# A change to a kernel

A Trainium2 kernel in raw Bass. Each change is traced through the code before it is run; then its result is given, and at the end why.

## The inputs

From the reference program:

~~~python
D_MODEL = 1024
BATCH = 1
SEQ = 128
DEPTH = 1
DEC_BATCH = 1
DEC_SEQ = 1024
PAST_LEN = 128
GRID_W = 64
D_FOURIER = 512
N_FOURIER_GROUPS = 8
FOURIER_GROUP = D_FOURIER // N_FOURIER_GROUPS
D_RWKV = D_MODEL - D_FOURIER
HEAD_SIZE = 64
N_RWKV_HEADS = D_RWKV // HEAD_SIZE
DECAY_LORA = 64
ICLR_LORA = 64
GATE_LORA = 128
D_RWKV_IN = 3 * D_RWKV + 2 * DECAY_LORA + 2 * ICLR_LORA + GATE_LORA
D_IN = D_FOURIER + D_RWKV_IN
D_FF = 2816
N_MOD = 9
RMS_EPS = 1e-6
GN_EPS = 64e-5
kernel_name = 'hybrid_fnet_rwkv7_diffusion_step'
_drawn_inputs = setup_inputs
def setup_inputs(seed: int = 0) -> dict:
    key = jax.random.key(seed)
    ks = jax.random.split(key, 32)
    f32 = jnp.float32
    def nrm(k, shape, s):
        return jax.random.normal(k, shape, f32) * s
    def unif(k, shape, lo, hi):
        return jax.random.uniform(k, shape, f32, lo, hi)
    L = DEPTH
    st_shape = (DEC_BATCH, DEPTH, N_RWKV_HEADS, HEAD_SIZE, HEAD_SIZE)
    return {
        'x_prompt': nrm(ks[0], (BATCH, SEQ, D_MODEL), 1.0),
        'x_sample': nrm(ks[1], (DEC_BATCH, DEC_SEQ, D_MODEL), 1.0),
        'state_fwd': nrm(ks[2], st_shape, 0.5),
        'state_bwd': nrm(ks[3], st_shape, 0.5),
        'c': nrm(ks[4], (DEC_BATCH, D_MODEL), 1.0),
        'c_ctx': nrm(ks[5], (D_MODEL,), 1.0),
        'w_mod': nrm(ks[6], (L, D_MODEL, N_MOD * D_MODEL), 0.5 * D_MODEL ** -0.5),
        'b_mod': nrm(ks[7], (L, N_MOD * D_MODEL), 0.02),
        'norm_g': 1.0 + nrm(ks[8], (L, 3, D_MODEL), 0.05),
        'ffn_w_gate': nrm(ks[9], (L, 2, D_MODEL, D_FF), D_MODEL ** -0.5),
        'ffn_w_up': nrm(ks[10], (L, 2, D_MODEL, D_FF), D_MODEL ** -0.5),
        'ffn_w_down': nrm(ks[11], (L, 2, D_FF, D_MODEL), D_FF ** -0.5),
        'w_in': nrm(ks[12], (L, D_MODEL, D_IN), D_MODEL ** -0.5),
        'shift_mu': unif(ks[13], (L, D_RWKV_IN), 0.2, 0.8),
        'decay_w0': unif(ks[14], (L, 2, D_RWKV), -6.0, -1.0),
        'decay_w2': nrm(ks[15], (L, 2, DECAY_LORA, D_RWKV), 0.5 * DECAY_LORA ** -0.5),
        'iclr_a0': nrm(ks[16], (L, 2, D_RWKV), 0.1),
        'iclr_a2': nrm(ks[17], (L, 2, ICLR_LORA, D_RWKV), 0.5 * ICLR_LORA ** -0.5),
        'gate_g2': nrm(ks[18], (L, GATE_LORA, D_RWKV), GATE_LORA ** -0.5),
        'k_k': 0.85 + nrm(ks[19], (L, D_RWKV), 0.05),
        'k_a': 1.0 + nrm(ks[20], (L, D_RWKV), 0.05),
        'r_k': nrm(ks[21], (L, D_RWKV), 0.1),
        'ln_x_w': 1.0 + nrm(ks[22], (L, D_RWKV), 0.05),
        'ln_x_b': nrm(ks[23], (L, D_RWKV), 0.02),
        'w_out': nrm(ks[24], (L, D_MODEL, D_MODEL), D_MODEL ** -0.5),
        'final_norm': 1.0 + nrm(ks[25], (D_MODEL,), 0.05),
    }
def setup_inputs(seed=0):
    import zlib
    import numpy as np
    out = dict(_drawn_inputs(seed))
    spreads = {}
    factors = {'state_fwd': 8.0, 'state_bwd': 8.0, 'ln_x_w': 8.0, 'ln_x_b': 34.479}
    for name, (base, spread) in spreads.items():
        noise = np.random.default_rng([zlib.crc32(name.encode()), seed]).standard_normal(out[name].shape)
        drawn = base * np.exp(spread * noise) if base else spread * noise
        out[name] = jnp.asarray(drawn.astype(out[name].dtype))
    for name, factor in factors.items():
        out[name] = (out[name] * factor).astype(out[name].dtype)
    return out
~~~

## The kernel

This version passes the check below. Parts that the changes do not touch are left out, as marked.

~~~python
from collections import namedtuple
from contextlib import ExitStack
from itertools import count
import numpy as np
import concourse.bass as bass
from concourse import mybir
ALU = mybir.AluOpType
ACT = mybir.ActivationFunctionType
F32 = mybir.dt.float32
F32R = mybir.dt.float32r
BF16 = mybir.dt.bfloat16
P = 128
D = 1024
KD = D // P
TS = 1024
TP = 128
T = TS + TP
NT = T // P
NC = 3
CW = T // NC
# ... lines 21 to 26 left out
NP = DH // P
HS = 64
NCH = T // HS
SCH = TS // HS
# ... lines 31 to 66 left out
        self.sem, self.names, self.n = sem, list(names), 0
# ... lines 68 to 73 left out
    def wait(self, eng, name):
        eng.wait_ge(self.sem, self.count[name])
# ... lines 76 to 99 left out
def keep_clock(pe, sb, out, columns, n=1):
    for _ in range(n):
        pe.matmul(out[:, 0:columns], sb["cst"][:, C_ID:C_ID + P], sb["cst"][:, 0:columns], start=True, stop=True)
# ... lines 103 to 109 left out
def open_stage(nc, io, sb):
    W = NMOD // 3
    with Stage(nc) as st, nc.psum_tensor("op_ps0", [P, 8, 512], F32) as ps, \
# ... lines 113 to 120 left out
        x_in, w_in = [st.sem(f"x_in{t}") for t in range(NT)], [st.sem(f"w_in{n}") for n in range(W)]
        c_zero = st.sem("c_zero")
        pe_t = Steps(st.sem("pe_s"), ["prm", "bias"] + [f"x{n}" for n in range(2 * NT)] +
                     [f"{name}{j}" for j in range(W) for name in ("sum", "turn")])
        dve_t = Steps(st.sem("dve_s"), ["prm", "bias"] + [f"x{n}" for n in range(0, 2 * NT, 2)] + ["c"] +
                      [name for j in range(W) for name in [f"sum{j}"] + [f"quad{j}_{q}" for q in range(4)] + [f"mod{j}"]] +
                      ["b", "sc", "g", "h"])
# ... lines 128 to 134 left out
        with st.block() as block:
            @block.sync
            def _(sp):
# ... lines 138 to 141 left out
                for j in range(W):
                    sp.dma_start(w[:, j, :, :], wsrc[:, :, j * D:(j + 1) * D]).then_inc(w_in[j], 16)
# ... lines 144 to 171 left out
            def _(pe):
# ... lines 173 to 190 left out
                for j in range(W):
                    pe.wait_ge(w_in[j], 16)
# ... lines 193 to 259 left out
class Modulation:
    COLS, BLOCKS = 768, 8
    def __init__(self, st, io, sb, tmp, ps):
        flat = tmp.rearrange("p a t -> p (a t)")
        self.sb, self.ps, self.w = sb, ps[:, 0:2 * self.COLS // P], flat[:, 0:self.COLS]
        self.acc = flat[:, self.COLS:3 * self.COLS].rearrange("p (s n) -> p s n", s=2)
        self.src = io["w_mod"].rearrange("l (k p) n -> p (l k) n", p=P)
        self.w_in, self.used, self.summed, self.kept = st.sem("mod_in"), st.sem("mod_used"), st.sem("mod_summed"), st.sem("mod_kept")
        self.steps = Steps(st.sem("mod_fix"), ["b", "sc", "g", "h"])
    def load(self, act, g, k):
# ... lines 270 to 273 left out
        act.dma_start(self.w, self.src[:, k, bass.ds(g * self.COLS + (NMOD // 3 * D - self.COLS), self.COLS)]).then_inc(self.w_in, 16)
    def slice(self, dve, g, k, vectors=(0, 1)):
        for s in vectors:
            if s == vectors[0]:
                dve.wait_ge(self.w_in, g * (16 * KD) + (16 * (k + 1) - 16 * KD))
# ... lines 279 to 296 left out
    def keep(self, dve, g):
        dve.wait_ge(self.summed, g - 1)
        n = self.COLS // P
        dve.tensor_scalar(self.sb["mod"][:, bass.ds(g * n + (NMOD // 3 * KD - 2 * n), n), :],
# ... lines 301 to 306 left out
        self.sb, self.order, self.ring, self.acc, self.ps = sb, order, ring, acc, ps
# ... lines 308 to 310 left out
        self.pe_t = Steps(st.sem("stat_pe"), [f"sum{c}" for c in range(NC)])
        self.act_t = Steps(st.sem("stat_act"), [f"sq{c}_{k}" for c, k in order] + ["root"])
        self.dve_t = Steps(st.sem("stat_dve"), [f"acc{c}_{k}" for c, k in rest] + ["mean", "inv"])
# ... lines 314 to 342 left out
class Norm:
    def __init__(self, st, sb, i, h_hi, h_lo, nrm, wide, ps, banks):
        self.sb, self.i, self.h_hi, self.h_lo, self.nrm, self.wide, self.ps, self.banks = sb, i, h_hi, h_lo, nrm, wide, ps, banks
        names = lambda name, c: [f"{name}{c}_{k}" for k in range(KD)]
        self.pe_t = Steps(st.sem("norm_pe"), [f"wide{c}" for c in range(NC)])
        self.act_t = Steps(st.sem("norm_act"), [x for c in range(NC) for x in names("hi", c)])
        self.dve_t = Steps(st.sem("norm_dve"), [f"wide{c}" for c in range(NC)] + [x for c in range(NC) for x in self.chunk(c)])
# ... lines 350 to 358 left out
    def ready(self, eng, c):
# ... lines 360 to 389 left out
    def dve_chunk(self, dve, c, behind={}):
        def lower(k):
            self.act_t.wait(dve, f"hi{c}_{k}")
            for s, a, b in parts(c):
                cols = slice(c * CW + a, c * CW + b)
                last = dve.scalar_tensor_tensor(self.h_lo[:, k, cols], self.temp(c, k)[:, a:b],
                                                self.shift(k, s), self.h_hi[:, k, cols].bitcast(F32), ALU.add, ALU.subtract)
# ... lines 397 to 411 left out
def ffn_stage(nc, io, sb, f, h_hi, h_lo):
# ... lines 413 to 415 left out
    with Stage(nc) as st, nc.psum_tensor(f"ff_ps{f}", [P, 8, 512], F32) as ps, \
# ... lines 417 to 432 left out
        def unit_src(g, u):
            if u in (D0, D1):
                return io["ffn_w_down"][0, f, bass.ds((g * 2 + (u - D0)) * P, P), :]
            src = io["ffn_w_gate"] if u in (G0, G1) else io["ffn_w_up"]
            m = u // 2
            return src[0, f].rearrange("(k p) n -> p k n", p=P)[:, :, bass.ds((g * 2 + m) * P, P)]
        def unit_dst(t, u, slot):
            return t[:, slot, :] if u in (D0, D1) else t[:, slot, :].rearrange("p (k n) -> p k n", k=KD)
        with st.block() as block:
# ... lines 442 to 456 left out
            def _(pe):
                def group(g, first, last_one=False, rest=None):
                    if first:
                        norm.pe(pe)
                    for t in range(TILES):
                        c, m = t // 2, t % 2
                        cols = slice(c * CW, (c + 1) * CW)
                        for which, base, free, done in ((G0, 0, gate_free, gate_done), (U0, 2, up_free, up_done)):
# ... lines 465 to 468 left out
                            for k in range(KD):
# ... lines 470 to 472 left out
                                last = mm3(pe, ps[:, base + t % 2, 0:CW], w_hi[:, u, ks], w_lo[:, u, ks],
                                           h_hi[:, k, cols], h_lo[:, k, cols], k == 0, k == KD - 1)
# ... lines 475 to 477 left out
                    for n in range(DOWNS):
# ... lines 479 to 484 left out
                        for m in range(2):
                            os = slice(o * P, (o + 1) * P)
                            cols = slice(c * CW, (c + 1) * CW)
                            last = mm3(pe, ps[:, 4 + n % DB, 0:CW], w_hi[:, D0 + m, os], w_lo[:, D0 + m, os],
                                       hid_hi[:, m, cols], hid_lo[:, m, cols], m == 0, m == 1)
# ... lines 490 to 560 left out
            def _(dve):
# ... lines 562 to 611 left out
                norm.ready(dve, NC - 1)
# ... lines 613 to 632 left out
def project_stage(nc, io, sb, h_hi, h_lo, zd, u):
    RAW = 2
    with Stage(nc) as st, nc.psum_tensor("pj_ps", [P, 8, 512], F32) as ps, \
# ... lines 636 to 644 left out
        wsrc = io["w_in"][0].rearrange("(k p) n -> p k n", p=P)
# ... lines 646 to 649 left out
        def load(sp, i, slot):
            col = (i + NU) * P if not isinstance(i, int) or i < NZ else (i - NZ) * P
            sp.dma_start(raw[:, slot, :].rearrange("p (k n) -> p k n", k=KD), wsrc[:, :, bass.ds(col, P)])\
              .then_inc(raw_in[slot], 16)
        with st.block() as block:
            @block.sync
            def _(sp):
                def store(i, b):
                    sp.wait_ge(shifted, i + 1)
                    dst = zd[bass.ds(i, 1), :, :].rearrange("a p t -> p (a t)")
                    sp.dma_start(dst, zo[:, b, :]).then_inc(z_out[b], 16)
# ... lines 661 to 678 left out
            def _(pe):
                def chunk(i, b, c, first=False):
                    cols = slice(c * CW, (c + 1) * CW)
# ... lines 682 to 684 left out
                    for k in range(KD):
# ... lines 686 to 688 left out
                        last = mm3(pe, ps[:, 4 * b + c, 0:CW], w_hi[:, b, ks], w_lo[:, b, ks],
                                   h_hi[:, k, cols], h_lo[:, k, cols], k == 0, k == KD - 1)
# ... lines 691 to 737 left out
            def _(dve):
# ... lines 739 to 752 left out
                def z_tile(i, b, stored):
                    m = mu[:, bass.ds(i, 1), :].rearrange("p a j -> p (a j)")
# ... lines 755 to 765 left out
                    for n, (dst, src, j) in enumerate(adds):
                        dve.wait_ge(own, i * ADDS + (n + 1))
                        ins = dve.scalar_tensor_tensor(dst, src, m[:, j:j + 1], dst, ALU.mult, ALU.add)
# ... lines 769 to 788 left out
def fourier_stage(nc, io, sb, u, md, xd, rw, zd, cleared):
    H = TS // 2
    HT = H // P
    with Stage(nc) as st, nc.psum_tensor("fo_ps", [P, 8, 512], F32) as ps, \
# ... lines 793 to 802 left out
        pe_t = Steps(st.sem("pe_s"), ["p0", "p1", "h"] + TOK + ["prompt", "mid"] + [f"{n}{j}" for j in range(NP) for n in "SC"])
        dve_t = Steps(st.sem("dve_s"), ["zero", "first", "e", "o"] + [n for n in TOK if n[0] == "e"] + ["mid"] +
                      [f"{n}{j}" for j in range(NP) for n in ("plus", "minus")])
        act_t = Steps(st.sem("act_s"), ["p0", "p1", "h"] + [n for n in TOK if n[0] == "o"] + ["prompt"] +
                      [f"S{j}" for j in range(NP)])
        with st.block() as block:
            @block.sync
            def _(sp):
# ... lines 811 to 815 left out
                for dst, name in ((rw.w2, "decay_w2"), (rw.a2, "iclr_a2")):
                    sp.dma_start(dst[:, :], io[name][0].rearrange("d i n -> (d i) n")[:, 0:P]).then_inc(weights_in, 16)
# ... lines 818 to 918 left out
def output_stage(nc, io, sb, rw, md, xd):
# ... lines 920 to 926 left out
    with Stage(nc) as st, nc.psum_tensor("op_ps", [P, 8, 512], F32) as ps, \
# ... lines 928 to 937 left out
        dve_t = Steps(st.sem("dve_s"), ["y", "centre", "w0", "w1", "var", "m0", "inv", "wide", "m1", "m2", "norm0", "norm1", "m3",
                                        "norm2", "m4", "bonus", "m5", "gate", "m6", "m7"] +
                      [n for o in range(KD) for n in [f"x{o}_{c}" for c in range(NC)] + [f"w{o + 2}"] * (o + 2 < KD)])
        pe_t = Steps(st.sem("pe_s"), ["mean", "gate", "var", "root0", "root1", "root2"] +
                     [f"o{o}_{c}" for o in range(KD) for c in range(NC)])
        wsrc = io["w_out"][0].rearrange("(k p) n -> p k n", p=P)
        with st.block() as block:
# ... lines 945 to 997 left out
            def _(pe):
                def product(o, c, k):
                    ks, cols = slice(k * P, (k + 1) * P), slice(c * CW, (c + 1) * CW)
                    return mm3(pe, ps[:, (o * NC + c) % 8, 0:CW], w_hi[:, o % 2, ks], w_lo[:, o % 2, ks],
                               m_hi[:, k, cols], m_lo[:, k, cols], k == 0, k == KD - 1)
# ... lines 1003 to 1099 left out
class Rwkv:
    def __init__(self, nc, last):
# ... lines 1102 to 1104 left out
        self.w2, self.a2, self.g2 = kept("w2", [P, P]), kept("a2", [P, P]), kept("g2", [P, P])
# ... lines 1106 to 1110 left out
    def others(self, nc, ctx):
# ... lines 1112 to 1120 left out
        self.bk = sbuf("bk", [P, 2, NCH, 2, HS])
        self.gr = sbuf("gr", [P, 2, 2, NCH, 2 * HS])
        self.bt = sbuf("bt", [P, 2, NCH, P])
        self.sv = sbuf("sv", [P, 2, 2, NCH, HS])
        wt = sbuf("wt", [P, 2, 2, NCH, HS])
        self.pc = sbuf("pc", [P, 2, NCH])
# ... lines 1127 to 1134 left out
def by_chunk(t):
    return t.rearrange("p (c n) -> p c n", c=NCH)
def reverse(t, d):
    return t[:, ::-1] if d else t
def head_sums(pe, sb, ps, x, tiles=range(NT)):
    for t in tiles:
        last = pe.matmul(ps[:, 2 * t:2 * t + 2], x[:, t * P:(t + 1) * P], sb["cst"][:, C_BLK:C_BLK + P:HS],
                         start=True, stop=True)
    return last
def spread(pe, sb, ps, wide, c):
    for t in range(NC):
        last = pe.matmul(ps[:, t * P:(t + 1) * P], wide[:, (c * NC + t) * P:(c * NC + t + 1) * P],
                         sb["cst"][:, C_ID:C_ID + P], start=True, stop=True)
    return last
def widen(eng, wide, inv):
    return eng.tensor_copy(wide.rearrange("p (u n) -> p u n", n=HS), inv[:, :].unsqueeze(2).to_broadcast([P, 2 * NT, HS]))
PP = {n: i for i, n in enumerate(("w0_0", "w0_1", "a0_0", "a0_1", "k_k", "k_a", "r_k", "ln_w", "ln_b", "one_ka"))}
PREP_PE = {0: ("a0_0", ), 1: ("a0_1", ), 2: ("ss_0", "ss_1"), 3: ("ss_2", ), 4: ("a0_2", ), 5: ("w0_0", ), 6: ("w0_1", ),
           7: ("kk_0", ), 8: ("kk_1", ), 9: ("kk_2", ), 10: ("w0_2", ), 11: ("a1_0", ), 12: ("a1_1", ), 13: ("a1_2", ),
           14: ("w1_0", ), 15: ("w1_1", ), 16: ("w1_2", )}
PREP_ACT = {2: ("kda0_0", ), 3: ("kda0_1", ), 4: ("sqrt", ), 6: ("kda0_2", ), 13: ("kda1_0", ), 14: ("kda1_1", ), 15: ("kda1_2", )}
PREP_DVE = {3: (("ss_0", "ss_1"), ("kd0_0", )), 4: (("ss_2", ), ("kd0_1", )), 5: ((), ("inv", )), 6: (("wide", ), ()),
            7: (("kd0_2", ), ("scan0_0", )), 8: (("kk_0", ), ("scan0_1", )), 9: (("kk_1", ), ()), 10: (("kk_2", ), ("ak0_0", )),
            11: (("ak0_1", ), ("scan0_2", )), 12: (("ak0_2", ), ()), 13: (("ak1_0", ), ()), 14: (("kd1_0", ), ("ak1_1", )),
            15: (("kd1_1", ), ("ak1_2", )), 16: (("kd1_2", ), ("scan1_0", )), 17: (("scan1_1", ), ("scan1_2", ))}
class Prep:
    ITEMS = [name for i in sorted(PREP_PE) for name in PREP_PE[i]]
    def __init__(self, st, io, sb, rw, zd, p, ps, weights=True):
        self.weights = weights
        self.io, self.sb, self.rw, self.zd, self.p, self.ps = io, sb, rw, zd, p, ps
        self.z_in, self.w_in = [st.sem(f"z_in{n}") for n in range(3)], [st.sem(f"w_in{n}") for n in range(2)]
        self.pe_t = Steps(st.sem("prep_pe"), self.ITEMS)
        self.act_t = Steps(st.sem("prep_act"), ["kraw", "sq"] + [x for i in range(NCH) for x in self.act_names(i)])
        self.dve_t = Steps(st.sem("prep_dve"), ["pn", "ka1"] + [x for i in range(NCH) for slot in range(2) for x in self.dve_names(i, slot)])
    def items(self, i):
        return list(PREP_PE.get(i, ()))
    def act_names(self, i):
        out = [x for x in self.items(i) if x[0] in "wa"]
        return out + list(PREP_ACT.get(i, ()))
    def dve_names(self, i, slot):
        return list(PREP_DVE.get(i, ((), ()))[slot])
    def of(self, name):
        return (self.act_t if name[0] in "wa" else self.dve_t)
# ... lines 1178 to 1188 stand in the diff
        for name in self.items(i):
            n = self.ITEMS.index(name)
            if n >= 2:
                before = self.ITEMS[n - 2]
                self.of(before).wait(pe, before)
            bank = self.ps[:, n % 2, :]
            if name.startswith("ss"):
                self.act_t.wait(pe, "sq")
                j = int(name[-1])
                last = head_sums(pe, self.sb, bank, rw.sq[:, :], range(j * NC, (j + 1) * NC))
            else:
                c = int(name[-1])
                if name[0] in "wa":
                    d, which = int(name[1]), "wa".index(name[0])
                    rows = slice(HS * d, HS * d + HS)
                    if self.weights:
                        pe.wait_ge(self.w_in[which], 16)
                    last = pe.matmul(bank[:, 0:CW], (rw.w2, rw.a2)[which][rows, :], rw.lora[rows, which, c * CW:(c + 1) * CW],
                                     start=True, stop=True)
                else:
                    self.dve_t.wait(pe, "wide")
                    last = spread(pe, self.sb, bank, rw.sq[:, :], c)
            self.pe_t.did(name, last)
    def act(self, act, i):
        rw, t = self.rw, self.act_t
        if i == 0:
            act.wait_ge(self.z_in[1], 16)
            self.dve_t.wait(act, "ka1")
            t.did("kraw", act.activation(rw.kk[:, :], rw.rkv[:, 1, :], ACT.Identity, scale=self.par("k_k")))
            t.wait(act, "kraw")
            t.did("sq", act.activation(rw.sq[:, :], rw.kk[:, :], ACT.Square))
        for name in self.act_names(i):
            if name == "sqrt":
                self.dve_t.wait(act, "ss_2")
                t.did(name, act.activation(rw.inv[:, :], rw.inv[:, :], ACT.Sqrt))
            elif name.startswith("kda"):
                d, c = int(name[3]), int(name[-1])
                cs = slice(c * NCH // NC, (c + 1) * NCH // NC)
# ... lines 1227 to 1229 left out
            else:
                d, c = int(name[1]), int(name[-1])
                self.pe_t.wait(act, name)
                dst = (rw.sw if name[0] == "w" else rw.ai)[d]
                t.did(name, act.activation(dst[:, c * CW:(c + 1) * CW], self.ps[:, self.ITEMS.index(name) % 2, 0:CW],
                                           ACT.Sigmoid, bias=self.par(f"{name[0]}0_{d}")))
    def dve_head(self, dve):
        at, t = PRM["w0"][0], self.dve_t
        t.did("pn", dve.tensor_copy(
            self.rw.pn[:, 0:9].unsqueeze(2),
            self.sb["prm"][:, at:at + 36].rearrange("p (n f) -> p n f", f=4)[:, :, bass.ds(self.p, 1)]))
        t.wait(dve, "pn")
        t.did("ka1", dve.tensor_scalar(self.par("one_ka"), self.par("k_a"), -1.0, 1.0, ALU.mult, ALU.add))
    def dve(self, dve, i, slot):
        rw, t = self.rw, self.dve_t
        for name in self.dve_names(i, slot):
            kind, c = name.split("_") if "_" in name else (name, "0")
            c, d = int(c), int(kind[-1]) if kind[-1].isdigit() else None
            cols, cs = slice(c * CW, (c + 1) * CW), slice(c * NCH // NC, (c + 1) * NCH // NC)
            if kind == "ss":
                self.pe_t.wait(dve, name)
                six = slice(c * 2 * NC, (c + 1) * 2 * NC)
                ins = dve.tensor_scalar(rw.inv[:, six], self.ps[:, self.ITEMS.index(name) % 2, six], 1e-24, None, ALU.max)
# ... lines 1253 to 1258 left out
            elif kind == "kk":
                self.pe_t.wait(dve, name)
                ins = dve.tensor_tensor(rw.kk[:, cols], self.ps[:, self.ITEMS.index(name) % 2, 0:CW], rw.kk[:, cols], ALU.mult)
            elif kind[:2] == "kd":
                self.act_t.wait(dve, f"kda{d}_{c}")
                ins = dve.tensor_tensor(rw.bk[:, d, cs, 1, :], rw.bk[:, d, cs, 1, :], by_chunk(rw.rkv[:, 1, :])[:, cs], ALU.mult)
            elif kind[:2] == "ak":
                t.wait(dve, f"kk_{c}")
                self.act_t.wait(dve, f"a{d}_{c}")
                ins = dve.tensor_tensor(rw.bk[:, d, cs, 0, :], by_chunk(rw.ai[d])[:, cs], by_chunk(rw.kk[:, :])[:, cs], ALU.mult)
            else:
                self.act_t.wait(dve, f"w{d}_{c}")
                ins = dve.tensor_tensor_scan(reverse(rw.sw[d][:, cols], d), rw.reset[:, 0:CW], reverse(rw.sw[d][:, cols], d), 0.0,
                                             ALU.mult, ALU.add)
            t.did(name, ins)
def diagonal(dram, h):
    step = BI * T + BI
    v = dram[h * HS * T:h * HS * T + HS // BI * step].rearrange("(b q) -> b q", q=step)[:, 0:BI * T]
    return v.rearrange("b (i c n) -> b i c n", i=BI, n=HS)[:, :, :, 0:BI]
Programs = namedtuple("Programs", "powers sync gpsimd tensor vector scalar spe_t sdve_t sact_t prep out_s")
def rw_pair(st, ps, io, sb, rw, zd, md, nd, ud, utd, p, front, ready):
    done, more = front is not None, p + 1 < NP
    GC, NU = 3, 6
    NG, NB, LANES = NCH // GC, NCH // NU, 2 * 2 * NCH
    G1 = 2 * NG
    rows_of = [slice(HS * h, HS * h + HS) for h in range(2)]
    work, ident = rw.work, sb["cst"][:, C_ID:C_ID + P]
    rkv = rw.rkv[:, :, :].rearrange("p n t -> p (n t)")
    raw = [by_chunk(work[:, d * T:(d + 1) * T]) for d in range(2)]
    zs = raw
    lane = lambda n: work[0:LANES, 2 * T + n * 512:2 * T + (n + 1) * 512].rearrange("p (k i j) -> p k i j", k=2, i=BI)
    ni, wi, wit, tmp = (lane(0), lane(1)), (lane(2), lane(3)), (lane(4), lane(5)), lane(6)
    spare = rw.bt[:, 1, :, :].rearrange("p c n -> p (c n)")
    noff = [by_chunk(spare[:, d * T:(d + 1) * T]) for d in range(2)]
    f = [by_chunk(rw.rkv[:, n, :]) for n in range(2)]
    x, xt, r1 = rw.x, rw.xt, rw.xt
    at = rw.bk[:, :, :, 0, :]
    y, yb, rows = rw.y[:, :], work[:, 2 * T:3 * T], rw.kk[:, :]
    cols = lambda t, c: t[:, c * CW:(c + 1) * CW]
# ... lines 1298 to 1304 stand in the diff
    post = lambda k, n: many(k, 0, 0, n) if done else []
    jobs = many("n", 0, 0, NB) + many("n", 1, 0, NB) + many("g", 0, 0, G1) + many("v", 0, 0, NG)
    jobs += [("s", 0, 0)] + many("b", 0, 0, NG) + many("a", 0, 0, NB) + many("z", 0, 0, NB) + post("mean", NC)
    jobs += many("f", 0, 0, NB) + many("g", 1, 0, 2) + many("w", 0, 0, NB) + many("g", 1, 2, 6) + many("q", 0, 0, NB)
    jobs += post("var", 1) + many("g", 1, 6, 10) + many("x", 0, 0, NB) + many("g", 1, 10, G1)
    jobs += many("u", 0, 0, 2 * NB) + post("rstd", NC) + many("f", 1, 0, NB) + many("z", 1, 0, NB) + many("y", 0, 0, NB) + post("gate", NC)
    jobs += many("b", 1, 0, NG) + many("w", 1, 0, NB) + many("a", 1, 0, NB) + many("q", 1, 0, NB) + many("rkk", 0, 0, NC)
    jobs += many("x", 1, 0, NB) + many("u", 1, 0, 2 * NB) + many("y", 1, 0, NB)
    name = lambda k, d, n: f"{k}{d}_{n}"
    on_act = lambda k, d, n: k in ("n", "v", "s", "b", "a", "z", "f", "q", "y") or k == "u" and n % 2 == 0
    on_dve = lambda k, d, n: k in ("n", "g", "w", "x", "mean", "var", "rstd", "gate", "rkk") or k == "u" and n % 2 == 1
    names = lambda k, d, a, b: [name(*job) for job in many(k, d, a, b)]
    inv_of = lambda d, a, b: [f"{k}{d}_{r}" for r in range(a, b) for k in ("times", "minus")]
    share = [0, 1, 2, 3, 5]
    act_of = lambda k, d: [name(*job) for job in jobs if job[:2] == (k, d) and on_act(*job)]
    odd = lambda d: [name("u", d, n) for n in range(1, 2 * NB, 2)]
    dve_names = ["pc0", "first0", "A0", "B0", "pc1", "first1", "A1", "B1", "K0", "R0"] + ["y"] * done
    dve_names += names("n", 0, 0, NB) + names("n", 1, 0, NB) + names("g", 0, 0, 8)
    for n in range(4):
        dve_names += inv_of(0, share[n], share[n + 1]) + [name("g", 0, 8 + n)]
    dve_names += inv_of(0, share[4], BI - 1) + ["t0"] + inv_of(1, 0, BI - 1) + ["t1", "K1", "R1"]
    dve_names += names("mean", 0, 0, NC * done) + names("g", 1, 0, 2) + names("w", 0, 0, NB) + names("g", 1, 2, 6)
    dve_names += names("var", 0, 0, done) + names("g", 1, 6, 10) + names("x", 0, 0, NB) + names("g", 1, 10, G1)
    dve_names += ["inv", "wide"] * done + ["rk0"] + odd(0) + names("rstd", 0, 0, NC * done) + names("bonus", 0, 0, NC * done)
    dve_names += names("gate", 0, 0, NC * done) + names("w", 1, 0, NB) + ["rk1"] + names("rkk", 0, 0, NC) + names("x", 1, 0, NB) + odd(1)
    dve_names += ["pp"]
    act_names = ["P0", "iP0", "P1", "iP1"] + act_of("n", 0) + act_of("n", 1) + act_of("v", 0) + act_of("s", 0) + act_of("b", 0)
    act_names += act_of("a", 0) + act_of("z", 0) + act_of("f", 0) + names("sq", 0, 0, NC * done) + act_of("q", 0) + ["sqrt"] * done
    act_names += act_of("u", 0) + act_of("f", 1) + act_of("z", 1) + names("affine", 0, 0, NC * done) + act_of("y", 0)
    act_names += act_of("b", 1) + act_of("a", 1) + act_of("q", 1) + act_of("u", 1) + act_of("y", 1)
    pe_t = Steps(st.sem("pe_s"), [name(*job) for job in jobs])
    dve_t = Steps(st.sem("dve_s"), dve_names)
    act_t = Steps(st.sem("act_s"), act_names)
    pool_t = Steps(st.sem("pool_s"), ["zero", "one"])
    n_out, n_in, u_out, u_in, t_out, t_in = ([st.sem(f"{n}{d}") for d in range(2)]
                                             for n in ("n_out", "n_in", "u_out", "u_in", "t_out", "t_in"))
    y_out, s_in, g_in, out_s = st.sem("y_out"), st.sem("s_in"), st.sem("g_in"), st.sem("out_s")
    bank = {job: n % 8 for n, job in enumerate(jobs)}
    spe_t = Steps(st.sem("spe_s"), [x for i in range(NCH) for x in (f"S{i}_0", f"S{i}_1", *[f"Y{i - 1}"] * (i > 0), f"M{i}",
                                                              *["st"] * (i == NPC + 1))] + [f"Y{NCH - 1}"])
    sdve_t = Steps(st.sem("sdve_s"), ["zero"] + [x for i in range(NCH) for x in
                                                 [f"S{i}_0", f"S{i}_1"] + [f"M{i}_0", f"M{i}_1"]])
    sact_t = Steps(st.sem("sact_s"), [x for i in range(NCH) for x in [f"Y{i}"] + ["st"] * (i == NPC)])
    spool_t = Steps(st.sem("spool_s"), [f"mp{i}_{d}" for i, d in SD])
    prep = Prep(st, io, sb, rw, zd, p + 1, ps[:, 6:8, :]) if more else None
    def copied(eng, k, d, n):
        if on_act(k, d, n):
            act_t.wait(eng, name(k, d, n))
        if on_dve(k, d, n):
            dve_t.wait(eng, name(k, d, n))
    def sync(sp):
        flat = lambda t, d: t[d][0:P * T].rearrange("(p t) -> p t", t=T)
        lanes = lambda t, h, b: t[(2 * h + b // 2) * NCH:(2 * h + b // 2 + 1) * NCH, b % 2]
        blocks = lambda t, h, b: diagonal(t, h)[b].rearrange("i c j -> c i j")
        HB = [(h, b) for h in range(2) for b in range(HS // BI)]
        def there(d):
            act_t.wait(sp, name("n", d, NB - 1))
            sp.dma_start(flat(nd, d), work[:, d * T:(d + 1) * T]).then_inc(n_out[d], 16)
            sp.wait_ge(n_out[d], 16)
            dve_t.wait(sp, "y" if done else "R0")
            for h, b in HB:
                sp.dma_start(lanes(ni[d], h, b), blocks(nd[d], h, b)).then_inc(n_in[d], 16)
        def back(d):
            dve_t.wait(sp, f"minus{d}_{BI - 2}")
            for h, b in HB:
                sp.dma_start(blocks(ud[d], h, b), lanes(wi[d], h, b)).then_inc(u_out[d], 16)
            dve_t.wait(sp, f"t{d}")
            for h, b in HB:
                sp.dma_start(blocks(utd[d], h, b), lanes(wit[d], h, b)).then_inc(t_out[d], 16)
            act_t.wait(sp, "iP1")
            sp.wait_ge(t_out[d], 16 * len(HB))
            sp.dma_start(xt[d].rearrange("p c n -> p (c n)"), flat(utd, d)).then_inc(t_in[d], 16)
            sp.wait_ge(u_out[d], 16 * len(HB))
            sp.dma_start(x[d].rearrange("p c n -> p (c n)"), flat(ud, d)).then_inc(u_in[d], 16)
        for d, key in enumerate(("state_fwd", "state_bwd")):
            sp.dma_start(rw.st[:, d, :], io[key][0, 0, bass.ds(p * 2, 2), :, :].rearrange("h v k -> (h v) k"))\
              .then_inc(s_in, 16)
        there(0)
# ... lines 1383 to 1388 stand in the diff
        if done:
            dve_t.wait(sp, name("gate", 0, NC - 1))
            sp.dma_start(md[bass.ds(p + (NP - 1), 1), :, :].rearrange("a p t -> p (a t)"), y).then_inc(y_out, 16)
        if more:
            pe_t.wait(sp, name("x", 1, NB - 1))
            dve_t.wait(sp, name("rkk", 0, NC - 1))
            prep.sync(sp)
            for sem in prep.z_in + prep.w_in:
                sp.wait_ge(sem, 16)
        sact_t.wait(sp, "st")
        for d, key in enumerate(("state_f", "state_b")):
            sp.dma_start(io[key][0, 0, bass.ds(p * 2, 2), :, :].rearrange("h v k -> (h v) k"), rw.m0[:, d, :])\
              .then_inc(out_s, 16)
        for d in range(2):
            sp.wait_ge(t_in[d], 16)
            sp.wait_ge(u_in[d], 16)
        sp.wait_ge(s_in, 32)
        sp.wait_ge(g_in, 16)
        if done:
            sp.wait_ge(y_out, 16)
        sp.wait_ge(out_s, 32)
    def gpsimd(pool):
        both = work[0:LANES, 2 * T + 1024:2 * T + 2048]
        dve_t.wait(pool, "y" if done else "R0")
        pool_t.did("zero", pool.memset(both, 0.0))
        pool_t.wait(pool, "zero")
        pool_t.did("one", pool.memset(both.rearrange("p (k i) -> p k i", i=BI * BI)[:, :, ::BI + 1], 1.0))
        if done:
            dve_t.wait(pool, "inv")
            dve_t.wait(pool, "wide")
        for i, d in SD:
            c = order[d][i]
            if i:
                sdve_t.wait(pool, f"M{i - 1}_{d}")
            else:
                sdve_t.wait(pool, "zero")
            spool_t.did(f"mp{i}_{d}", pool.tensor_scalar(rw.mp[:, d, :], old(i, d), rw.pc[:, d, c:c + 1], None, ALU.mult))
    def tensor(pe):
        def heads(out, q, w, v):
            for j in range(NU):
                for h in range(2):
                    last = pe.matmul(out[rows_of[h], j * HS:(j + 1) * HS], w(rows_of[h], h, q * NU + j),
                                     v(rows_of[h], h, q * NU + j), start=True, stop=True)
            return last
        def pair(k, d, q, count, one):
            for j in range(count):
                for h in range(2):
                    ins = one(ps[:, bank[k, d, 2 * q + h], :], rows_of[h], h, q * count + j, j)
                    if j == count - 1:
                        pe_t.did(name(k, d, 2 * q + h), ins)
# ... lines 1439 to 1447 stand in the diff
                copied(pe, *jobs[n - 8])
            out = ps[:, n % 8, :]
            if k in ("g", "u") and q % 2 == 0:
                continue
            if k == "g":
                if q == 1:
                    dve_t.wait(pe, f"R{d}")
                pair(k, d, q // 2, GC, lambda out, rows, h, c, j: pe.matmul(
                    out[:, j * P:(j + 1) * P], rw.bk[rows, d, c, :, :].rearrange("p b n -> p (b n)"),
                    rw.ar[rows, d, :, c * HS:(c + 1) * HS], start=True, stop=True))
                continue
            if k == "u":
                copied(pe, "x", d, q // 2)
                copied(pe, "z", d, q // 2)
                pair(k, d, q // 2, NU, lambda out, rows, h, c, j: pe.matmul(
                    out[0:HS, j * HS:(j + 1) * HS], x[d][rows, c, :], zs[d][rows, c, :], start=True, stop=True))
                continue
            if k == "n":
                if q == 0:
                    dve_t.wait(pe, f"B{d}")
                last = heads(out, q, lambda rows, h, c: rw.bk[rows, d, c, 0, :],
                             lambda rows, h, c: rw.ar[rows, d, 0, c * HS:(c + 1) * HS])
            elif k in ("b", "v"):
                if k == "b" and d and q == 0:
                    pe_t.wait(pe, name("f", 1, NB - 1))
                for j in range(GC):
                    c = q * GC + j
                    src = rw.bk[:, d, c, :, :].rearrange("p b n -> p (b n)") if k == "b" else \
                        rkv[:, 2 * T + (c - 1) * HS:2 * T + (c + 1) * HS]
                    last = pe.transpose(out[:, j * P:(j + 1) * P], src, ident)
            elif k == "s":
                pe.wait_ge(s_in, 32)
                for h in range(2):
                    for dd in range(2):
                        last = pe.matmul(out[rows_of[h], dd * HS:(dd + 1) * HS], rw.st[rows_of[h], dd, :],
                                         ident[rows_of[h], rows_of[h]], start=True, stop=True)
# ... lines 1484 to 1512 left out
            elif k in ("mean", "rkk"):
                dve_t.wait(pe, "y" if k == "mean" else "rk1")
                for x_ in (y, ) if k == "mean" else (rw.sq, rw.kk):
                    last = pe.matmul(out[:, 0:CW], sb["cst"][:, C_BLK:C_BLK + P], cols(x_, q),
# ... lines 1517 to 1523 left out
            else:
                last = pe.matmul(out[:, 0:CW], rw.g2[:, :], cols(rw.lora[:, 2, :], q), start=True, stop=True)
# ... lines 1526 to 1533 left out
                                 old(i, d)[rows_of[h]], start=True, stop=True)
            spe_t.did(f"S{i}_{d}", last)
        def m_part(i, d):
            c = order[d][i]
            sdve_t.wait(pe, f"S{i}_{d}")
            for h in range(2):
                last = pe.matmul(ps[rows_of[h], 4, d * HS:(d + 1) * HS], rw.bt[:, d, c, HS * h:HS * h + HS],
                                 rw.sv[:, d, h, c, :], start=True, stop=True)
            if d:
                spe_t.did(f"M{i}", last)
        def y_part(i):
            if i:
                sact_t.wait(pe, "st" if i == NPC + 1 else f"Y{i - 1}")
            out = lambda d, h: ps[rows_of[h], 5, d * HS:(d + 1) * HS]
            for d in range(2):
                c = order[d][i]
                for h in range(2):
                    pe.matmul(out(d, h), old(i, d)[rows_of[h]], rw.ar[rows_of[h], d, 1, c * HS:(c + 1) * HS],
                              start=d == 0, stop=False)
            for d in range(2):
                c = order[d][i]
                for h in range(2):
                    last = pe.matmul(out(d, h), rw.sv[:, d, h, c, :], rw.gr[:, d, h, c, HS:2 * HS], start=False, stop=d == 1)
            spe_t.did(f"Y{i}", last)
        for i in range(NCH):
            for d in range(2):
                s_part(i, d)
            if i:
                y_part(i - 1)
            else:
                keep_clock(pe, sb, ps[:, 4, P:3 * P], 2 * P, 2)
            for d in range(2):
                m_part(i, d)
            if i == NPC + 1:
                sact_t.wait(pe, f"Y{NPC}")
                for h in range(2):
                    for d in range(2):
# ... lines 1571 to 1580 stand in the diff
        out = ps[:, bank[k, d, q], 0:GC * P]
        six = out.rearrange("p (c n) -> p c n", c=NU)
        cs = slice(q * NU, (q + 1) * NU)
        if k == "n":
            last = copy(raw[d][:, cs, :], six)
        elif k == "b":
            last = copy(rw.bt[:, d, q * GC:(q + 1) * GC, :], out.rearrange("p (c n) -> p c n", c=GC))
        elif k == "v":
            src = out[HS:P].rearrange("p (c h n) -> p h c n", c=GC, h=2)
            for dd in range(2):
                for h in range(2):
                    last = copy(rw.sv[HS:P, dd, h, q * GC:(q + 1) * GC, :], src[:, h])
        elif k == "a":
            last = copy(at[:, d, cs, :], six)
        elif k == "s":
            if done:
                eng.wait_ge(front.out_s, 32)
            for h in range(2):
                last = copy(rw.m0[rows_of[h], :, :], out[rows_of[h], 0:P].rearrange("p (d n) -> p d n", d=2))
        elif k == "z":
            if q == 0:
                eng.wait_ge(n_out[d], 16)
            last = copy(zs[d][:, cs, :], six)
        elif k == "f":
            if d == 0 and q == 0:
                dve_t.wait(eng, "R1")
            last = copy(f[d][:, cs, :], six)
        elif k == "q":
            last = copy(r1[d][:, cs, :], six)
        elif k == "u":
            last = neg(rw.gr[0:HS, d, q % 2, q // 2 * NU:(q // 2 + 1) * NU, 0:HS], six[0:HS])
        else:
            last = neg(rw.ar[:, d, 0, q * NU * HS:(q + 1) * NU * HS], out)
        tr.did(name(k, d, q), last)
    def vector(dve):
        did = dve_t.did
        def ends(d):
# ... lines 1618 to 1648 left out
                    dve.wait_ge(n_in[d], 16 * 8)
                    pool_t.wait(dve, "one")
                    if d:
                        dve_t.wait(dve, f"minus0_{BI - 2}")
                else:
                    dve_t.wait(dve, f"minus{d}_{r - 1}")
                j = r if d else BI - 1 - r
                rows, cs = (slice(j + 1, BI), slice(0, j + 1)) if d else (slice(0, j), slice(j, BI))
                shape = [LANES, 2, rows.stop - rows.start, cs.stop - cs.start]
                t = tmp[:, :, rows, cs]
                did(f"times{d}_{r}", dve.tensor_tensor(t, ni[d][:, :, rows, j:j + 1].to_broadcast(shape),
                                                       wi[d][:, :, j:j + 1, cs].to_broadcast(shape), ALU.mult))
                dve_t.wait(dve, f"times{d}_{r}")
                did(f"minus{d}_{r}", dve.tensor_tensor(wi[d][:, :, rows, cs], wi[d][:, :, rows, cs], t, ALU.subtract))
        def turn(d):
            dve_t.wait(dve, f"minus{d}_{BI - 2}")
            did(f"t{d}", dve.tensor_copy(wit[d], wi[d].rearrange("p k i j -> p k j i")))
        def product(k, d):
            for q in range(NB):
                pe_t.wait(dve, name(k, d, q))
                xs = x[d][:, q * NU:(q + 1) * NU, :]
                did(name(k, d, q), dve.tensor_tensor(
                    xs, xs, ps[:, bank[k, d, q], 0:NU * HS].rearrange("p (c n) -> p c n", c=NU),
                    ALU.subtract if k == "w" else ALU.add))
        def out_of(k, c):
            pe_t.wait(dve, name(k, 0, c))
            return ps[:, bank[k, 0, c], 0:CW]
        def both(d):
            if d == 1 and done:
                pe_t.wait(dve, name("rstd", 0, NC - 1))
            dve_t.wait(dve, f"R{d}")
            did(f"rk{d}", dve.scalar_tensor_tensor(by_chunk((rw.sq, rw.kk)[d][:, :]), by_chunk(rw.ar[:, d, 1, :]),
                                                   rw.pn[:, PP["r_k"]:PP["r_k"] + 1], rw.bk[:, d, :, 1, :],
                                                   ALU.mult, ALU.mult))
        def inner(d):
            for q in range(1, 2 * NB, 2):
                finish(dve, dve_t, "u", d, q, dve.tensor_copy, lambda o, i: dve.tensor_scalar(o, i, -1.0, None, ALU.mult))
# ... lines 1686 to 1695 stand in the diff
            write(d, 0)
        write(0, 1)
        receive(0)
        if done:
            front.sact_t.wait(dve, f"Y{NCH - 1}")
            did("y", dve.tensor_tensor(y, y, yb, ALU.add))
        for d in range(2):
            outside(d)
        for n in range(8):
            masked(0, n)
        for n in range(4):
            invert(0, share[n], share[n + 1])
            masked(0, 8 + n)
        invert(0, share[4], BI - 1)
        turn(0)
        invert(1, 0, BI - 1)
        turn(1)
        write(1, 1)
        receive(1)
        if done:
            for c in range(NC):
                did(name("mean", 0, c), dve.scalar_tensor_tensor(cols(y, c), out_of("mean", c), -1.0 / HS, cols(y, c),
                                                                 ALU.mult, ALU.add))
        for n in range(0, 2):
            masked(1, n)
        product("w", 0)
        for n in range(2, 6):
            masked(1, n)
        if done:
            pe_t.wait(dve, name("var", 0, 0))
            did(name("var", 0, 0), dve.tensor_scalar(norm_inv, ps[:, bank["var", 0, 0], 0:2 * NT], 1.0 / HS, GN_EPS,
                                                     ALU.mult, ALU.add))
        for n in range(6, 10):
            masked(1, n)
        product("x", 0)
        for n in range(10, G1):
# ... lines 1732 to 1739 left out
        if done:
            for c in range(NC):
                did(name("rstd", 0, c), dve.tensor_tensor(cols(y, c), out_of("rstd", c), cols(y, c), ALU.mult))
            for c in range(NC):
                act_t.wait(dve, name("affine", 0, c))
                did(name("bonus", 0, c), dve.tensor_tensor(cols(y, c), cols(y, c), cols(rw.bonus, c), ALU.add))
            for c in range(NC):
                dve_t.wait(dve, name("bonus", 0, c))
                did(name("gate", 0, c), dve.tensor_tensor(cols(y, c), out_of("gate", c), cols(y, c), ALU.mult))
        product("w", 1)
        both(1)
        for c in range(NC):
            did(name("rkk", 0, c), dve.tensor_tensor(cols(rw.bonus, c), out_of("rkk", c), cols(rw.rkv[:, 2, :], c), ALU.mult))
# ... lines 1753 to 1758 left out
        if more:
            dve_t.wait(dve, "pp")
            prep.dve_head(dve)
        for i in range(NCH):
# ... lines 1763 to 1767 left out
            if more:
                prep.dve(dve, i, 0)
            for d in range(2):
                c = order[d][i]
                new = rw.st[:, d, :] if i == NPC - 1 else rw.m[:, (i + 1) % 2, d, :]
# ... lines 1773 to 1776 left out
            if more:
                prep.dve(dve, i, 1)
    def powers(act, d):
        ready.dve_t.wait(act, f"scan{d}_{NC - 1}")
        act_t.did(f"P{d}", act.activation(rw.e1[d], rw.sw[d], ACT.Exp, scale=-DECAY))
        act_t.did(f"iP{d}", act.activation(rw.e2[d], rw.sw[d], ACT.Exp, scale=DECAY))
    def scalar(act, behind):
# ... lines 1784 to 1799 left out
        if done:
            for c in range(NC):
                dve_t.wait(act, name("mean", 0, c))
                act_t.did(name("sq", 0, c), act.activation(cols(rows, c), cols(y, c), ACT.Square))
# ... lines 1804 to 1810 left out
        if done:
            for c in range(NC):
                dve_t.wait(act, name("rstd", 0, c))
                act_t.did(name("affine", 0, c), act.activation(cols(y, c), cols(y, c), ACT.Identity, bias=par("ln_b"),
# ... lines 1815 to 1823 left out
        if more:
            prep.act(act, 0)
        for i in range(NCH):
# ... lines 1827 to 1831 left out
            if i == NPC:
# ... lines 1833 to 1836 left out
            if more and i + 1 < NCH:
                prep.act(act, i + 1)
                if i + 1 == NCH - 1:
                    behind.powers(act, 0)
    return Programs(powers, sync, gpsimd, tensor, vector, scalar, spe_t, sdve_t, sact_t, prep, out_s)
def rw_pairs(nc, io, sb, rw, zd, md, nd, ud, utd):
    with Stage(nc) as st, nc.psum_tensor(fresh("g_ps"), [P, 8, 512], F32) as ps:
        pairs = [None]
        st.tag = "_first"
        first, ones = Prep(st, io, sb, rw, zd, 0, ps[:, 6:8, :], weights=False), st.sem("ones")
        for p in range(NP):
            st.tag = f"_{p}"
            pairs.append(rw_pair(st, ps, io, sb, rw, zd, md, nd, ud, utd, p, pairs[-1], pairs[-1].prep if p else first))
        with st.block() as block:
# ... lines 1851 to 1860 left out
            def _(pe):
                for i in range(NCH):
# ... lines 1863 to 1866 left out
            def _(dve):
# ... lines 1868 to 1872 left out
                for i in range(NCH):
# ... lines 1874 to 1878 left out
            def _(act):
                for i in range(NCH):
# ... lines 1881 to 1887 left out
        rw = Rwkv(nc, last)
        fourier_stage(nc, io, sb, u, md, xd, rw, zd, cleared)
    return rw
def out_stage(nc, io, sb):
    RING = 8
    with Stage(nc) as st, nc.psum_tensor("ou_ps", [P, RING, 512], F32) as ps, \
# ... lines 1894 to 1897 left out
        with st.block() as block:
# ... lines 1899 to 1929 left out
            def _(sp):
                for t in range(NT):
                    sp.wait_ge(copied[0], t + 1)
                    sp.wait_ge(copied[1], t + 1)
                    dst = io["y_sample"][0, t * P:(t + 1) * P, :] if t * P < TS else io["y_prompt"][0, :, :]
                    sp.dma_start(dst, rows[:, t, :]).then_inc(stored, 16)
                sp.wait_ge(stored, 16 * NT)
def program(nc, io, upto=99):
    with ExitStack() as ctx:
        def keep(name, shape, dt=F32):
            return ctx.enter_context(nc.sbuf_tensor(name, shape, dt))
        sb = {"cst": keep("cst", [P, NCST]), "prm": keep("prm", [P, NPRM]), "mod": keep("mod", [P, NMOD * KD, 2]),
              "bmod": keep("bmod", [P, NMOD * KD]), "inv": keep("inv", [P, NT]), "cs": keep("cs", [P, KD, 2])}
        zd = nc.dram_tensor("z_dram", [NZ, P, T], F32).ap()
# ... lines 1944 to 1966 left out
def kernel(**inputs):
# ... lines 1968 to 1970 left out
    arrays = {name: np.ascontiguousarray(a) for name, a in inputs.items()}
    for name, a in zip(("consts", "feat", "dft_s", "dft_p", "alternate"), constants()):
        arrays[name] = np.ascontiguousarray(a)
    io = {name: nc.dram_tensor(name, a.shape, mybir.dt.from_np(a.dtype), kind="ExternalInput").ap()
          for name, a in arrays.items()}
    for name, shape in OUTPUTS:
        io[name] = nc.dram_tensor(name, shape, F32, kind="ExternalOutput").ap()
# ... lines 1978 to 1980 left out
~~~

## The check

Each version is built for the chip and then run in the instruction-level simulator with its race detector on. The run must end, and the outputs must be finite and agree with the reference within bounds. A version can fail by a data race, a semaphore race, a deadlock, NaN or inf, wrong values, a read of memory that it has not written, or a refusal by the build. The simulator fills memory that was never written with NaN and refuses most reads of bytes that still belong to an earlier tile.

## Change 1, to the kernel above

~~~diff
--- before.py
+++ after.py
@@ -1178,11 +1178,13 @@
     def par(self, name):
         return self.rw.pn[:, PP[name]:PP[name] + 1]
     def sync(self, sp):
-        rw, cols = self.rw, bass.ds(self.p * P, P)
+        rw = self.rw
         for n in (1, 0, 2):
             sp.dma_start(rw.rkv[:, n, :], self.zd[bass.ds(self.p + NP * n, 1), :, :].rearrange("a p t -> p (a t)"))\
               .then_inc(self.z_in[n], 16)
-        for dst, name, sem in ((rw.w2, "decay_w2", self.w_in[0]), (rw.a2, "iclr_a2", self.w_in[1])) * self.weights:
+    def sync_weights(self, sp):
+        cols = bass.ds(self.p * P, P)
+        for dst, name, sem in ((self.rw.w2, "decay_w2", self.w_in[0]), (self.rw.a2, "iclr_a2", self.w_in[1])):
             sp.dma_start(dst[:, :], self.io[name][0].rearrange("d i n -> (d i) n")[:, cols]).then_inc(sem, 16)
     def pe(self, pe, i):
         rw = self.rw
@@ -1298,7 +1300,7 @@
     norm_inv = rw.mp[:, 0, 0:2 * NT]
     par = lambda n: rw.pp[:, PP[n]:PP[n] + 1]
     order = [list(range(SCH, NCH)) + list(range(SCH)), list(range(NCH - 1, SCH - 1, -1)) + list(range(SCH - 1, -1, -1))]
-    NPC = NCH - SCH
+    NPC, OPENING = NCH - SCH, 5
     SD = [(i, d) for i in range(NCH) for d in range(2)]
     old = lambda i, d: rw.m0[:, d, :] if i == NPC else rw.m[:, i % 2, d, :]
     many = lambda k, d, a, b: [(k, d, q) for q in range(a, b)]
@@ -1383,6 +1385,9 @@
         there(1)
         back(0)
         back(1)
+        if more:
+            ready.pe_t.wait(sp, Prep.ITEMS[-1])
+            prep.sync_weights(sp)
         if done:
             pe_t.wait(sp, name("gate", 0, NC - 1))
         sp.dma_start(rw.g2[:, :], io["gate_g2"][0][:, bass.ds(p * P, P)]).then_inc(g_in, 16)
@@ -1439,9 +1444,8 @@
         if done:
             front.sact_t.wait(pe, f"Y{NCH - 1}")
             front.sdve_t.wait(pe, f"M{NCH - 1}_1")
-        else:
-            for sem in ready.z_in:
-                pe.wait_ge(sem, 16)
+        for sem in ready.z_in:
+            pe.wait_ge(sem, 16)
         ready.act_t.wait(pe, f"w1_{NC - 1}")
         for n, (k, d, q) in enumerate(jobs):
             if n >= 8:
@@ -1571,10 +1575,10 @@
                         last = pe.matmul(ps[rows_of[h], 5, 2 * P + d * HS:2 * P + (d + 1) * HS], rw.st[rows_of[h], d, :],
                                          ident[rows_of[h], rows_of[h]], start=True, stop=True)
                 spe_t.did("st", last)
-            if more and prep.items(i):
+            if i < OPENING or not (more and prep.items(i)):
+                keep_clock(pe, sb, ps[:, 0, P:3 * P], 2 * P)
+            if more:
                 prep.pe(pe, i)
-            else:
-                keep_clock(pe, sb, ps[:, 0, P:3 * P], 2 * P)
         y_part(NCH - 1)
     def finish(eng, tr, k, d, q, copy, neg):
         pe_t.wait(eng, name(k, d, q))
@@ -1686,10 +1690,9 @@
         if done:
             front.spe_t.wait(dve, f"Y{NCH - 1}")
             front.sdve_t.wait(dve, f"M{NCH - 1}_1")
-        else:
-            for sem in ready.z_in:
-                dve.wait_ge(sem, 16)
-            ready.dve_t.wait(dve, f"scan1_{NC - 1}")
+        for sem in ready.z_in:
+            dve.wait_ge(sem, 16)
+        ready.dve_t.wait(dve, f"scan1_{NC - 1}")
         for d in range(2):
             ends(d)
             read(d)
~~~

### Trace

1. Diff, hunk by hunk.
 - Prep.sync loses its second loop; the new sync_weights holds it. Touches rw.w2, rw.a2, w_in[0..1].
 - `NPC, OPENING = NCH - SCH, 5`: NCH = 1152/64 = 18, SCH = 16, NPC = 2.
 - sync in rw_pair: after back(1), if more, a wait on ready.pe_t, then prep.sync_weights.
 - tensor: the ready.z_in waits become unconditional.
 - tensor loop end: keep_clock on bank 0, columns 128..383, now also for i < 5 when prep has items; prep.pe is called for every i when more.
 - vector: the z_in waits and the scan1_2 wait become unconditional.

2. Who must still load the weights? Old text: `... * self.weights`, so the object with weights=False loaded none. `first` is built with weights=False and never calls sync_weights in the printed code; its matmuls skip `pe.wait_ge(self.w_in[which], 16)`. Each rw_pair with more builds a prep with the default weights=True for p + 1 and calls sync_weights once. NP = 512/128 = 4, so p = 0, 1, 2 load column blocks 1, 2, 3; p = 3 has more False. `cols` was a local of sync and is redefined in sync_weights; sync no longer uses it. No name is left dangling, and no prep runs on the previous block's weights.

3. Does the early load overwrite weights still being read? The readers of rw.w2 and rw.a2 are the "w"/"a" matmuls of a Prep. In pair p the current contents were last read by `ready`: `first` for p = 0, the previous pair's prep otherwise. The added wait is `ready.pe_t.wait(sp, Prep.ITEMS[-1])`. ITEMS follows sorted PREP_PE: index 0 a0_0, then a0_1, ss_0, ... and finally key 16, w1_2. pe_t is built on ITEMS in that order and each item calls did once, in the same order, so this wait is the full count. The Trainium skill's TensorE page says matmuls start and complete in program order, so the count covers every earlier read. The next readers, prep's own matmuls, wait w_in >= 16. Both sides of the write are ordered.

4. Can w_in be met by other increments? Each of the two semaphores gets one DMA of 16 in its pair and one threshold of 16. The DMA page's warning about two DMAs in flight on one semaphore does not apply. SP still executes `for sem in prep.z_in + prep.w_in: sp.wait_ge(sem, 16)`, so the transfers are also collected before the end. That settles completion.

5. Could the new SP wait hang? In pair 0, SP stands after back(1), which already needed DVE's t1. PE cannot enter jobs until `ready.act_t.wait(pe, "w1_2")`, and that ACT step reads PE's w1_2. So PE's item count is full long before back(1) finishes. For p = 1 it is the same with prep of pair 0: its w1_2 is issued at i = 16 of pair 0's loop, and needs w_in from pair 0's SP program, which is earlier on the SP queue. That queue position waits only on pair 0 events. No cycle forms.

6. Unconditional z_in on PE and DVE. For p = 1, ready is pair 0's prep; its three z_in semaphores each receive 16 from prep.sync, issued in pair 0 after pe x1_2 and dve rkk0_2, both before the recurrence. SP itself waits for them. Threshold 16 against a single increment of 16 is met exactly. The DVE wait on scan1_2: PREP_DVE key 17 has slot 1 ("scan1_2",), the last name in the dve list, executed in `prep.dve(dve, 17, 1)`, ahead of the next pair's vector program on the same queue. These are redundant or stronger waits; nothing is removed except the branch.

7. New PE item calls. prep.pe(pe, 17): items(17) is `PREP_PE.get(17, ())`, empty, and its body is only `rw = self.rw` and the loop, so nothing is issued. For i = 5..16 with more, the condition is `i < 5 or not (True)`: no keep_clock, prep only, as before. For i = 0..4 keep_clock precedes prep.pe. For more False, keep_clock at all 18 trips.

8. Does keep_clock on bank 0 collide with a reader? It writes 256 fp32 columns, inside one bank, from sb["cst"], which holds constants. The PSUM page says two engines on one bank × quadrant raise an error, so all bank 0 readers matter. Within trip i the order on PE is s_part, y_part(i - 1), m_part(i, 0), m_part(i, 1), keep_clock. m_part begins with `sdve_t.wait(pe, f"S{i}_{d}")`, so DVE's S steps of the trip, both directions, are complete. M goes to bank 4, Y and st to bank 5, prep to banks 6 and 7 (`ps[:, 6:8, :]`). If S lives in bank 0 (its lines are left out), DVE has finished it at that point, and the next S is behind keep_clock on PE. This holds for i = 0, 2 and 4 alike; at i = 3 the extra st step uses bank 5. An ss, kk or a0 evacuation reads only 6 or 7.

9. Accumulation bits: keep_clock has start=True, which clears bits over bank 0. Is a group open there? Y{i}, the group with start=False matmuls, is in bank 5. An S sum ended before its DVE step. Nothing open in bank 0 is shown.

10. Leftover jobs in bank 0 at i = 0. With done True the jobs number 116, and y1_0..2 stand at 113..115, banks 1..3; job 112, u1_5, is bank 0, read by DVE ahead of its S steps. With p = 0 the ten post jobs (3 + 1 + 3 + 3) vanish: 106 jobs, y1 at 103, 104, 105, so bank 0 last holds y1_1, evacuated by ACT. This mapping never met keep_clock(bank 0) at i = 0 before, so it needs its own answer. Before keep_clock PE waits sdve S0_0 and S0_1. ACT's y evacuations write rw.ar[:, d, 0, ...]; order[1][0] = 17 lies in y1_2's range (12..17), so an S matmul for that chunk using ar must follow y1_2, and ACT, strict FIFO by the Trainium skill's PSUM page, has then passed y1_1. The printed part of s_part shows only `old(i, d)` as its moving operand; the other operand and the waits before it are left out. Two printed writes of the same moment lean on those waits too: `keep_clock(pe, sb, ps[:, 4, P:3 * P], 2 * P, 2)` into bank 4 (u1_3 in job 100), and prep.pe at i = 1 into bank 7, where y1_0 (job 103) sat. No printed line shows a missing wait.

11. Neighbours and rules: the new matmul keeps the operand shapes of the other keep_clock call; sync_weights issues the same [128, 128] transfers from SP. No SBUF, PSUM tensor or semaphore is added.

12. Weighing. The overwrite of w2/a2 is closed by the full ready.pe_t count; the added waits are met by single increments on earlier queue positions. The riskiest new access is keep_clock's write to bank 0 at i = 0 of pair 0, with `sdve_t.wait(pe, f"S{i}_{d}")` in front of it, and ACT's y1_1 resting on left-out waits. The printed lines give no fault, so the forecast is a pass, with a bank collision as the residual risk.

Verdict before the run: it passes the check (chance of passing: 88 in 100).

### Result

The version passed the check. It also gave the right result on a Trainium2 chip.

## Why change 1 passed

A near version failed with a data race:

~~~text
RaceCondition: Single-core race (core 0)
READ(rw_rkv) without proper synchronization with prior op WRITE(rw_rkv) that updates z_in0_0 to 16, but this READ only waited on z_in0_0 >= 0. The prior op is SDMA packets on HWDGE queue of SP (qSPDynamicHW) engines 0,1,2,3,4,5,6,7,8,9,10,11,12,13,14,15 (#192 on engine 0).
Prior Instruction I-6328 :  SP DMACopy out=[dt.float32@rw_rkv_set:[[3456, 128], [1, 1152]]] in=[dt.float32@z_dram_set+147456:[[1152, 128], [1, 1152]]] queue=qSPDynamicHW mode=Copy oob_is_err=True cce_op=AluOpType.bypass single_packet=False ant_dge_precooked=True  update:S[z_in0_0]+=16
[cut]
~~~

From that version to this one:

~~~diff
--- before.py
+++ after.py
@@ -1445,7 +1445,6 @@
             front.sact_t.wait(pe, f"Y{NCH - 1}")
             front.sdve_t.wait(pe, f"M{NCH - 1}_1")
-        else:
-            for sem in ready.z_in:
-                pe.wait_ge(sem, 16)
+        for sem in ready.z_in:
+            pe.wait_ge(sem, 16)
         ready.act_t.wait(pe, f"w1_{NC - 1}")
         for n, (k, d, q) in enumerate(jobs):
@@ -1692,8 +1691,7 @@
             front.spe_t.wait(dve, f"Y{NCH - 1}")
             front.sdve_t.wait(dve, f"M{NCH - 1}_1")
-        else:
-            for sem in ready.z_in:
-                dve.wait_ge(sem, 16)
-            ready.dve_t.wait(dve, f"scan1_{NC - 1}")
+        for sem in ready.z_in:
+            dve.wait_ge(sem, 16)
+        ready.dve_t.wait(dve, f"scan1_{NC - 1}")
         for d in range(2):
             ends(d)
~~~

The weak spot is `rw.rkv`. In the passing kernel, `Prep.sync` issued the `rw.w2`/`rw.a2` loads behind the three `rkv` loads on SP's queue, and PE waited `w_in`. The DMA page's rule: a completion increment is a strongly ordered write, landing after every earlier write of that SDMA engine. With the 128-partition loads on all 16 engines, `w_in` at 16 therefore likely vouched for `rkv` too, carried to DVE through the PE and ACT steps.

Change 1 issues the weights earlier, through `sync_weights`, so `w_in` no longer says anything about `rkv`. SP's own wait on `prep.z_in` does not hold DVE or PE.

The near version waited `ready.z_in` only under `else`, that is for the first pair. Its message fits: `z_dram_set+147456` is block 1 (128 × 1152), the r block for p = 1; the write raises `z_in0_0` to 16, and the READ waited only for 0. The reader is not named; DVE's `receive` is likely, its body being left out. Here `for sem in ready.z_in:` with `dve.wait_ge(sem, 16)` runs in every pair; the PE copy covers the v block for the "v" transposes. The weights' overwrite is held by `ready.pe_t.wait(sp, Prep.ITEMS[-1])`.

The trace in hindsight. The forecast was right, but the trace missed the main hazard. Steps 3 and 4 decide the weight move soundly: the last item is w1_2, and each w_in gets one 16.

Step 6 is false in "redundant or stronger waits": without the z_in waits for later pairs, the near version races on `rw_rkv`, `z_in0_0` being awaited at 0 instead of 16. Step 12 is false in "riskiest new access is keep_clock's write to bank 0"; the riskiest is the later pairs' read of `rw.rkv`.

The job counts of step 10 recount correctly: 116 and 106, y1 at 113..115 and 103..105. Steps 8 and 10 leaned on left-out S lines; the pass settles their bank doubt for the simulator, and the chip run gave the right result.

To carry over. When a DMA is moved ahead of others on its queue, list which consumers relied on its semaphore to vouch for the earlier transfers, and check that each now waits on those transfers' own semaphores in every iteration, not only the first.
